# A change to a kernel

A Trainium2 kernel in raw Bass. Each change is traced through the code before it is run; then its result is given, and at the end why.

## The inputs

From the reference program:

~~~python
D_MODEL = 1024
BATCH = 1
SEQ = 1024
DEPTH = 1
SB_HEADS = 8
SB_HEAD_DIM = 64
SB_WIDTH = SB_HEADS * SB_HEAD_DIM
SB_BLOCK = 128
ML_HEADS = 4
ML_HEAD_DIM = 128
ML_WIDTH = ML_HEADS * ML_HEAD_DIM
ML_CHUNK = 64
CONV_WIDTH = 4
PEER_HEADS = 8
PEER_N_KEYS = 128
PEER_N_EXPERTS = PEER_N_KEYS * PEER_N_KEYS
PEER_QUERY_DIM = 256
PEER_HALF = PEER_QUERY_DIM // 2
PEER_TOPK = 16
PEER_TOKEN_BLOCK = 128
RMS_EPS = 1e-6
O_SB = 3 * SB_WIDTH
O_MLQK = O_SB + 2 * ML_WIDTH
O_MLV = O_MLQK + ML_WIDTH
O_MLO = O_MLV + ML_WIDTH
O_MLIF = O_MLO + 2 * ML_HEADS
IN_COLS = O_MLIF + 2 * D_MODEL
kernel_name = 'hybrid_sba_mlstm_peer'
_drawn_inputs = setup_inputs
def setup_inputs(seed: int = 0) -> dict:
    key = jax.random.key(seed)
    ks = jax.random.split(key, 18)
    f32 = jnp.float32
    nrm = lambda k, shape: jax.random.normal(k, shape, f32)
    return {
        'x': nrm(ks[0], (BATCH, SEQ, D_MODEL)),
        'norm_mix_w': 1.0 + 0.02 * nrm(ks[1], (DEPTH, D_MODEL)),
        'w_in': nrm(ks[2], (DEPTH, D_MODEL, IN_COLS)) * D_MODEL ** -0.5,
        'conv_w': nrm(ks[3], (DEPTH, CONV_WIDTH, 2 * ML_WIDTH)) * CONV_WIDTH ** -0.5,
        'conv_b': 0.02 * nrm(ks[4], (DEPTH, 2 * ML_WIDTH)),
        'b_igate': 0.1 * nrm(ks[5], (DEPTH, ML_HEADS)),
        'b_fgate': 3.0 + 3.0 * jax.random.uniform(ks[6], (DEPTH, ML_HEADS), f32),
        'mlstm_norm_w': 1.0 + 0.02 * nrm(ks[7], (DEPTH, ML_WIDTH)),
        'w_branch_sb': nrm(ks[8], (DEPTH, SB_WIDTH, D_MODEL)) * SB_WIDTH ** -0.5,
        'w_branch_ml': nrm(ks[9], (DEPTH, ML_WIDTH, D_MODEL)) * ML_WIDTH ** -0.5,
        'w_out': nrm(ks[10], (DEPTH, D_MODEL, D_MODEL)) * D_MODEL ** -0.5,
        'norm_ffn_w': 1.0 + 0.02 * nrm(ks[11], (DEPTH, D_MODEL)),
        'peer_w_query': nrm(ks[12], (DEPTH, D_MODEL, PEER_HEADS * PEER_QUERY_DIM)) * D_MODEL ** -0.5,
        'peer_keys1': nrm(ks[13], (DEPTH, PEER_HEADS, PEER_N_KEYS, PEER_HALF)) * PEER_HALF ** -0.5,
        'peer_keys2': nrm(ks[14], (DEPTH, PEER_HEADS, PEER_N_KEYS, PEER_HALF)) * PEER_HALF ** -0.5,
        'peer_u': nrm(ks[15], (DEPTH, PEER_N_EXPERTS, D_MODEL)) * D_MODEL ** -0.5,
        'peer_v': 0.5 * nrm(ks[16], (DEPTH, PEER_N_EXPERTS, D_MODEL)),
        'norm_final_w': 1.0 + 0.02 * nrm(ks[17], (D_MODEL,)),
    }
def setup_inputs(seed=0):
    import zlib
    import numpy as np
    out = dict(_drawn_inputs(seed))
    spreads = {}
    factors = {'conv_b': 3.329, 'b_igate': 8.0, 'mlstm_norm_w': 3.095, 'norm_final_w': 2.878}
    for name, (base, spread) in spreads.items():
        noise = np.random.default_rng([zlib.crc32(name.encode()), seed]).standard_normal(out[name].shape)
        drawn = base * np.exp(spread * noise) if base else spread * noise
        out[name] = __import__('jax').numpy.asarray(drawn.astype(out[name].dtype))
    for name, factor in factors.items():
        out[name] = (out[name] * factor).astype(out[name].dtype)
    return out
~~~

## The kernel

This version passes the check below. Parts that the changes do not touch are left out, as marked.

~~~python
import itertools
from contextlib import ExitStack
import numpy as np
import concourse.bass as bass
from concourse import mybir
F32 = mybir.dt.float32
I32 = mybir.dt.int32
U32 = mybir.dt.uint32
ALU = mybir.AluOpType
ACT = mybir.ActivationFunctionType
AX = mybir.AxisListType
P = 128
T = 1024
D = 1024
KD = D // P
TT = T // P
NCH = 512
EPS = 1e-6
SB_HEADS, SB_DIM = 8, 64
PAIRS = SB_HEADS // 2
ML_HEADS, ML_DIM = 4, 128
CONV = 4
PH, NKEYS, TOPK = 8, 128, 16
NSEL = PH * TOPK
QT = 2 * PH
# ... lines 26 to 31 left out
NT = 2
N = NT * P
NB = TT // NT
SBA_SCALE = float(SB_DIM) ** -0.5
# ... lines 36 to 44 stand in the diff
UNITS = PROJ1 + PROJ2[1:] + BULK + BRML + OUTP + QRY
NU = len(UNITS)
UNIT_AT = {u: n for n, u in enumerate(UNITS)}
WR = 3
def build(nc, xT, x, vecs, w_feat, w_if, w_tok, w_merge, w_out, w_query, keysT, uv, rows, out):
    ctx = ExitStack()
    with ctx:
        def sem(name):
            return ctx.enter_context(nc.semaphore(name))
        def sb(name, shape, dt=F32):
            return ctx.enter_context(nc.sbuf_tensor(name, shape, dt))
# ... lines 56 to 62 stand in the diff
        tri = sb("tri", [P, P])
        pick = sb("pick", [P, 72])
        maskm = sb("maskm", [P, N])
        sel = sb("sel", [ML_HEADS, ML_HEADS, P])
        ident4 = sb("ident4", [ML_HEADS, ML_HEADS])
        wif = sb("wif", [P, KD, 36])
        keys_sb = sb("keys_sb", [P, PAIRS, T])
        vals_sb = sb("vals_sb", [P, TT, SB_HEADS * SB_DIM])
        cmat = sb("cmat", [P, ML_HEADS, ML_DIM + 1])
# ... lines 72 to 77 left out
        wt = sb("wt", [P, WR, KD * P])
        A_SBQ = KD * N
# ... lines 80 to 91 stand in the diff
        ht = cut(0, KD * N).rearrange("p (t d) -> p t d", d=D)
        sbq = cut(A_SBQ, 4 * N).rearrange("p (h t) -> p h t", h=4)
# ... lines 94 to 109 stand in the diff
        drow = area[0:36, A_EXT + 3 * N:A_EXT + 4 * N]
        ex = cut(A_EXT + 4 * N, 2 * N)
        th = ex.rearrange("p (u t) -> p u t", u=2)
        ktok = ex
        qw = cut(A_EXT + 6 * N, N)
        sqb = qw
        pre = cut(A_EXT + 6 * N, 2 * (N + 4)).rearrange("p (u t) -> p u t", u=2)
        sgt = cut(A_EXT + 7 * N, 2 * N).rearrange("p (u t) -> p u t", u=2)
        vw = cut(A_EXT + 9 * N, NT * (ML_DIM + 1)).rearrange("p (j c) -> p j c", c=ML_DIM + 1)
# ... lines 119 to 126 stand in the diff
        HP = P // 2
        rowsb = sb("rowsb", [P, RS, 2 * D])
        early = rowsb[:, 0, :]
        rem_early = early[:, 0:4 * N].rearrange("p (u t) -> p u t", u=4)
# ... lines 131 to 140 stand in the diff
        top = sb("top", [P, PH, TOPK])
        topi = sb("topi", [P, PH, TOPK], U32)
# ... lines 143 to 149 left out
        hnrow = sb("hnrow", [P, HR, D])
        fnorm = sb("fnorm", [P, D])
        acc7 = sb("acc7", [P, D])
# ... lines 153 to 159 left out
        sum7 = sb("sum7", [P, 2])
        HQ = D // PAIRS
# ... lines 162 to 179 stand in the diff
            return X[:, n, :] if n < 4 else yacc[:, n // 2 - 2, n % 2 * NCH:(n % 2 + 1) * NCH]
        consts_set, vec_loaded, wif_loaded = sem("consts_set"), sem("vec_loaded"), sem("wif_loaded")
        N_CONST = 17
        x_done = [sem(f"x_done{b}") for b in range(8)]
        x_taken = [sem(f"x_taken{b}") for b in range(8)]
        w_loaded = [sem(f"w_loaded{u}") for u in range(WR)]
        x_loaded = [sem(f"x_loaded{t}") for t in range(NT)]
        xsq_ready, xstd_ready, scale_ready = sem("xsq_ready"), sem("xstd_ready"), sem("scale_ready")
        th_ready, rem_ready, wts_ready = sem("th_ready"), sem("rem_ready"), sem("wts_ready")
        neg_ready, ln_ready, m_ready, em_ready, exp_step = (sem(n) for n in (
            "neg_ready", "ln_ready", "m_ready", "em_ready", "exp_step"))
        conv_done, silu_th, qk_ready = sem("conv_done"), sem("silu_th"), sem("qk_ready")
        ex_ready, vw_ready, c_ready = sem("ex_ready"), sem("vw_ready"), sem("c_ready")
        q_ready, qs_ready, rinv_ready, yml_ready = sem("q_ready"), sem("qs_ready"), sem("rinv_ready"), sem("yml_ready")
        kept, mgs_ready, mg_ready = sem("kept"), sem("mgs_ready"), sem("mg_ready")
        xrow_loaded, nrow_loaded = [sem(f"xrow_loaded{t}") for t in range(NT)], sem("nrow_loaded")
# ... lines 196 to 204 stand in the diff
        h7_loaded, f7_loaded = sem("h7_loaded"), sem("f7_loaded")
        dot_done, gelu_done, wg_done, diag_done, v_done = (sem(n) for n in (
            "dot_done", "gelu_done", "wg_done", "diag_done", "v_done"))
        y7_part, sum7_ready = sem("y7_part"), sem("sum7_ready")
        y7_ready, ss7_ready, std7_ready, rs7_ready, o7_ready, o7_stored = (sem(n) for n in (
            "y7_ready", "ss7_ready", "std7_ready", "rs7_ready", "o7_ready", "o7_stored"))
# ... lines 211 to 231 left out
        def put(key, bank, signals=1):
# ... lines 233 to 284 left out
        def bank(key):
            return place[key][0]
        def ready(eng, key, part=None):
# ... lines 288 to 415 left out
        with nc.Block() as block:
            @block.sync
            def _(sp):
# ... lines 419 to 459 left out
                def mix(b):
                    if b == 0:
# ... lines 462 to 469 left out
                        sp.dma_start(fnorm[:, :], rows[1:2, :].broadcast_to([P, D])).then_inc(f7_loaded, 16)
# ... lines 471 to 505 left out
                for c in range(2):
                    sp.wait_ge(o7_ready, TT + c)
                    sp.dma_start(out[(TT - 1) * P:TT * P, c * NCH:(c + 1) * NCH],
                                 acc7[:, c * NCH:(c + 1) * NCH]).then_inc(o7_stored, 16)
                sp.wait_ge(o7_stored, (TT + 1) * 16)
            @block.tensor
            def _(pe):
# ... lines 513 to 537 left out
                def query(b, unit):
                    g, m = divmod(unit[1], 4)
                    w = weights(b, unit)
                    for f in range(4):
                        key = ("qry", b, g, f // 2)
                        at = f % 2 * N
# ... lines 544 to 573 left out
                def branch(b, unit, src):
# ... lines 575 to 577 left out
                    for f in range(2):
                        for c in range(4):
                            at = (4 * f + c) * P
# ... lines 581 to 583 left out
                def mix(b):
                    t0 = NT * b
                    for k in range(N_NORM):
                        if k == 1:
                            pe.wait_ge(scale_ready, b + 1)
                            for c in range(4):
                                vacant(pe, ("xt", b, c))
                                for f in range(2):
                                    for t in range(NT):
                                        at = f * N + t * P
# ... lines 594 to 607 left out
                    def logits(v, g):
                        hp, il = queries[v]
                        n = min(NCH, (t0 + il + 1) * P - g * NCH)
                        for h in range(2):
                            own = slice(h * SB_DIM, (h + 1) * SB_DIM)
                            vacant(pe, ("z", b, v, g, h))
                            at = bank(("z", b, v, g, h))
                            pe.matmul(B(at)[:, 0:n], sbq[own, hp, il * P:(il + 1) * P],
                                      keys_sb[own, hp, g * NCH:g * NCH + n], start=True, stop=True).then_inc(x_done[at], 1)
                    def flip(v, h, g):
# ... lines 618 to 622 left out
                        for j in range(m):
                            at = (4 * g + j) * P
# ... lines 625 to 639 left out
                    rem, left, wT, mask, span = SBA_AREA[b]
# ... lines 641 to 683 left out
                    for k in range(N_MIX):
# ... lines 685 to 739 left out
                        if AT_BML <= k < AT_BML + 4:
                            if k == AT_BML:
                                pe.wait_ge(yml_ready, (b + 1) * ML_HEADS)
                            branch(b, BRML[k - AT_BML], mlq)
                        yield
                    for k in range(N_OUT):
                        if k < KD:
                            pe.wait_ge(mg_ready, KD * b + k + 1)
                            output(b, OUTP[k])
                        yield
                    for k in range(N_HN):
                        if k == 1:
                            for t in range(NT):
                                pe.wait_ge(hn_ready, t0 + t + 1)
                                for c in range(2):
                                    key = ("hT", b, t, c)
                                    vacant(pe, key)
                                    for j in range(4):
                                        at = (4 * c + j) * P
# ... lines 759 to 761 left out
                    for k in range(N_QRY):
# ... lines 763 to 766 left out
                        if b == 0 and k == 2:
                            emptied(pe, ("qry", 0, 0, 0))
                            pe.wait_ge(kT_loaded[0], 16)
# ... lines 770 to 778 left out
                        if k >= 4 and k % 4 == 0:
# ... lines 780 to 782 left out
                            pe.wait_ge(kT_loaded[g % 2], 16 * (2 * b + g // 2 + 1))
# ... lines 784 to 791 left out
                def add_rows(i, p):
# ... lines 793 to 796 left out
                    for c in range(D // NCH):
                        if p == 0 and i > 0:
                            pe.wait_ge(y7_ready, 2 * (i - 1) + c + 1)
                        for k in (2 * p, 2 * p + 1):
                            s = k % RS
                            for r in range(2):
                                at = (r + k) % 2 * HP
# ... lines 804 to 820 left out
            def _(pool):
# ... lines 822 to 856 left out
                for i in range(TT):
                    for k in range(NSEL):
                        if i == 0 and k == 0:
                            pool.wait_ge(first_ready, 1)
                        elif i == 0 and k == TOPK:
                            pool.wait_ge(experts_ready, 1)
                        elif k % 32 == 0:
                            pool.wait_ge(experts_ready, 4 * i + k // 32 + 1)
# ... lines 865 to 871 left out
            def _(act):
# ... lines 873 to 878 left out
                def keep(key, to, src, fn=ACT.Copy, **kw):
                    ready(act, key)
                    act.activation(to, src, fn, **kw).then_inc(x_taken[bank(key)], 1)
                def load_x(b, t):
                    if t == 0:
# ... lines 884 to 897 stand in the diff
                        act.wait_ge(o7_stored, 16 * i)
                    act.dma_start(acc7[:, :], h_dram[i * P:(i + 1) * P, :]).then_inc(h7_loaded, 16)
                def store_out(i):
                    act.wait_ge(o7_ready, i + 1)
                    act.dma_start(out[i * P:(i + 1) * P, :], acc7[:, :]).then_inc(o7_stored, 16)
                def mix(b):
# ... lines 904 to 909 stand in the diff
                            act.wait_ge(xsq_ready, NT * (b + 1))
                            act.activation(ssq[:, NT:2 * NT], ssq[:, 0:NT], ACT.Sqrt, scale=1.0 / D,
                                           bias=eps[:, 0:1]).then_inc(xstd_ready, 1)
                        if k == 2:
                            if b == 0:
                                act.wait_ge(vec_loaded, 16)
                            for i in range(t0 - NT, t0):
                                if i in H_AWAY:
                                    act.wait_ge(h_stored[i], 16)
                            for c in range(KD):
                                key = ("xt", b, c // 2)
                                ready(act, key)
                                ins = act.activation(xn[:, c, :], B(bank(key))[:, c % 2 * N:(c % 2 + 1) * N], ACT.Copy,
                                                     scale=vec[:, V_NORM1 + c:V_NORM1 + c + 1])
# ... lines 924 to 938 left out
                    def shares(v, g):
                        n = min(NCH, (t0 + queries[v][1] + 1) * P - g * NCH)
# ... lines 941 to 943 left out
                        for h in range(2):
                            keep(("z", b, v, g, h), rem[:, (2 * v + h) % 4, g * NCH:g * NCH + n],
                                 B(bank(("z", b, v, g, h)))[:, 0:n], ACT.Tanh, scale=0.5 * SBA_SCALE)
                        for h in range(2):
                            emptied(act, ("z", b, v, g, h))
                            r_ = rem[:, (2 * v + h) % 4, g * NCH:g * NCH + n]
                            act.activation(r_, r_, ACT.Copy, scale=-0.5, bias=0.5).then_inc(rem_ready, 1)
                    def turn(v, h, g):
                        key = ("flip", b, v, h, g)
                        m = min(4, t0 + queries[v][1] + 1 - 4 * g)
                        if v > 0:
# ... lines 955 to 963 stand in the diff
                        if logits_at(b, k - 1):
                            shares(*logits_at(b, k - 1))
                        if values_at(b, k) is not None:
                            hp, il = queries[values_at(b, k)]
                            key = ("y", b, values_at(b, k))
                            keep(key, sbq[:, hp, il * P:(il + 1) * P], B(bank(key))[:, 0:P])
                    def proj2(k):
# ... lines 971 to 975 left out
                        if k == 6:
# ... lines 977 to 980 left out
                            act.activation(lrow, lrow, ACT.Exp, scale=-1.0).then_inc(em_ready, 1)
                        if 2 <= k < 2 + N_CONV:
                            n = k - 2
                            key = ("mlqk", b, n)
                            at = V_CONV + n * (CONV + 1) + CONV - 1
# ... lines 986 to 991 left out
                            ins = act.activation((mlq if n < 4 else mlk)[:, n % 4, :], B(bank(key))[:, 0:N], ACT.Identity,
                                                 scale=vec[:, at:at + 1], bias=vec[:, at + 1:at + 2])
# ... lines 994 to 998 left out
                        if 4 <= k < 4 + N_CONV:
# ... lines 1000 to 1004 left out
                            act.activation(th[:, n % 2, :], src[:, n % 4, :], ACT.Tanh, scale=0.5).then_inc(silu_th, 1)
# ... lines 1006 to 1022 left out
                    def load_keys(g):
                        act.dma_start(kTc[:, g % 2, :], keysT[:, 4 * g:4 * g + 4, :].rearrange("p c k -> p (c k)")
                                     ).then_inc(kT_loaded[g % 2], 16)
                    for k in range(N_MIX):
                        h, s = divmod(k, 4)
                        if 1 <= k <= len(BULK):
                            name, n = BULK[k - 1]
                            key = (name, b, n)
                            if name == "mlo":
                                keep(key, mlo[:, n, :], B(bank(key))[:, 0:N], ACT.Tanh, scale=0.5)
                            if name == "gsb":
                                if n % 2 == 0 and n >= 2:
                                    act.wait_ge(mgs_ready, 4 * b + n // 2)
                                if n % 2 == 1 and n >= 3:
# ... lines 1037 to 1043 stand in the diff
                        if h < ML_HEADS and s == 3:
                            ready(act, ("nd", b, h), 1)
                            act.activation(sqb, X[:, 1, 0:N], ACT.Square)
                            act.activation(mlq[:, h, :], X[:, 1, 0:N], ACT.Copy).then_inc(kept, 1)
                            if b < NB - 1:
# ... lines 1049 to 1057 stand in the diff
                        if k == AT_ROWS:
                            act.wait_ge(q_ready, b + 1)
                            act.activation(arow, arow, ACT.Sqrt, scale=4.0).then_inc(qs_ready, 1)
                        yield
                    for k in range(N_OUT):
                        if k == KD and b == 0:
                            act.activation(ss7[:, 1:2], eps[:, 0:1], ACT.Sqrt)
                        if k == 0:
                            act.wait_ge(yml_ready, ML_HEADS * (b + 1))
                            act.dma_start(nrow, rows[0:1, :].broadcast_to([P, D])).then_inc(nrow_loaded, 16)
                            for g in range(2):
                                load_keys(g)
                        yield
                    for k in range(N_HN):
                        for t in range(NT):
                            if k == 0:
                                emptied(act, ("o", b, 2 * t + 1))
                                if t0 + t in H_AWAY:
                                    act.dma_start(h_dram[(t0 + t) * P:(t0 + t + 1) * P, :], ht[:, t, :]
                                                  ).then_inc(h_stored[t0 + t], 16)
                                if b > 0:
                                    act.wait_ge(dot_done, (t0 - 1) * NSEL)
                                act.activation(quarters(hnrow[:, (t0 + t) % HR, :]), hrow(b, t), ACT.Square,
                                               accum_out=ssq[:, t:t + 1]).then_inc(ssq_ready, 1)
                            if k == 2:
                                for c in range(2):
                                    key = ("hT", b, t, c)
                                    keep(key, hnT[:, 4 * c:4 * c + 4, t * P:(t + 1) * P],
                                         B(bank(key)).rearrange("p (k t) -> p k t", k=4))
                        if k == 0:
                            act.wait_ge(ssq_ready, t0 + NT)
                            act.activation(ssq[:, NT:2 * NT], ssq[:, 0:NT], ACT.Sqrt, scale=1.0 / D,
                                           bias=eps[:, 0:1]).then_inc(std_ready, 1)
                        yield
                    for k in range(N_QRY):
# ... lines 1093 to 1101 stand in the diff
                            load_x(b + 1, (k - 7) // 2)
                        if b == 0 and k == 2:
                            key = ("qry", 0, 0, 0)
                            keep(key, qT[:, 0:2, :], X[:, 0, :].rearrange("p (c t) -> p c t", c=2))
                            keep(("sc0", 0), wide[:, 0:2 * P], X[:, 0, 0:2 * P])
                        if k >= 4 and k % 4 == 0:
                            g = k // 4 - 1
                            ready(act, ("qry", b, g, 1))
                            for f in range(1 if (b, g) == (0, 0) else 0, 2):
                                key = ("qry", b, g, f)
# ... lines 1112 to 1119 stand in the diff
                                    if b > 0:
                                        act.wait_ge(experts_ready, 4 * (t0 - 1) + 4)
# ... lines 1122 to 1131 stand in the diff
                    if (i, first) == (0, 0):
                        act.wait_ge(first_ready, 1)
                    else:
                        act.wait_ge(experts_ready, 4 * i + (first + count) // 2)
# ... lines 1136 to 1140 left out
                def spread(i, p):
                    if i == 0 and p % 16 == 0:
                        act.wait_ge(gate_step, 3 * (p // 16) + (6 if p > 0 else 3))
                    elif i == 0 and p == 8:
                        act.wait_ge(gate_step, 6)
                    elif i == 1 and p % 16 == 0:
# ... lines 1147 to 1150 left out
                    for k in (2 * p, 2 * p + 1):
                        s = k % RS
                        act.activation(wg[:, s:s + 1], gmt[:, s:s + 1], ACT.Copy,
                                       scale=gate[:, i % 2, k:k + 1]).then_inc(wg_done, 1)
# ... lines 1155 to 1159 left out
                def norm(i):
                    act.wait_ge(y7_ready, 2 * (i + 1))
                    act.activation(wide[:, 0:D], acc7[:, :], ACT.Square, accum_out=ss7[:, 0:1]).then_inc(ss7_ready, 1)
                    act.wait_ge(ss7_ready, i + 1)
                    act.activation(ss7[:, 1:2], ss7[:, 0:1], ACT.Sqrt, scale=1.0 / D, bias=eps[:, 0:1]).then_inc(std7_ready, 1)
# ... lines 1165 to 1174 left out
                for i in range(TT):
                    for p in range(PP):
# ... lines 1177 to 1179 left out
                            norm(i - 1)
                        if i > 0 and p == 7:
# ... lines 1182 to 1190 stand in the diff
                        if i * PP + p in GATES_AT:
                            gates(*GATES[GATES_AT[i * PP + p]][1:])
                        if 1 < i + 1 < TT and p == PP - 2:
                            gates(i + 1, 0, PH)
                act.activation(ss7[:, 1:2], eps[:, 0:1], ACT.Sqrt)
                for c in range(2):
                    act.wait_ge(y7_ready, 2 * (TT - 1) + c + 1)
                    act.activation(wide[:, c * NCH:(c + 1) * NCH], acc7[:, c * NCH:(c + 1) * NCH], ACT.Square,
                                   accum_out=sum7[:, c:c + 1]).then_inc(sum7_ready, 1)
                    if c == 0:
                        act.wait_ge(sum7_ready, 1)
                        act.activation(ss7[:, 0:1], sum7[:, 0:1], ACT.Identity, scale=1.0 / D, bias=eps[:, 0:1]).then_inc(sum7_ready, 1)
                act.wait_ge(sum7_ready, 3)
                act.activation(ss7[:, 1:2], sum7[:, 1:2], ACT.Sqrt, scale=1.0 / D, bias=ss7[:, 0:1]).then_inc(std7_ready, 1)
            @block.vector
            def _(dve):
# ... lines 1207 to 1212 left out
                def mix(b):
                    t0 = NT * b
# ... lines 1215 to 1223 left out
                    rem, left, wT, mask, span = SBA_AREA[b]
                    for k in range(N_PROJ1):
                        if k == 0:
                            dve.wait_ge(xsq_ready, NT * (b + 1))
                            dve.memset(mask[:, span - (t0 + NT) * P:span - P], 0.0)
                            mark(dve.tensor_copy(mask[:, span - P:span], tri[:, :]))
                        yield
                    def scan(v, h):
                        m = (t0 + queries[v][1] + 1) * P
                        r_ = rem[:, (2 * v + h) % 4, :]
                        g_ = key_groups(b)
                        before = sum(2 * NV * key_groups(c) for c in range(b))
# ... lines 1236 to 1238 left out
                        mark(dve.tensor_tensor_scan(left[:, span - m:span][:, ::-1], r_[:, 0:m][:, ::-1],
                                                    mask[:, span - m:span][:, ::-1], 1.0, ALU.mult, ALU.max))
                        settle()
                        dve.tensor_tensor(r_[:, 0:m], left[:, span - m + 1:span + 1], left[:, span - m:span],
                                          ALU.subtract).then_inc(wts_ready, 1)
# ... lines 1244 to 1252 stand in the diff
                            scan(v, h)
                    def conv(n):
                        key = ("mlqk", b, n)
                        dst = (mlq if n < 4 else mlk)[:, n % 4, :]
                        emptied(dve, key)
                        for lag in range(CONV - 1, 0, -1):
                            at = V_CONV + n * (CONV + 1) + CONV - 1 - lag
                            lo = lag if b == 0 else 0
                            ins = dve.scalar_tensor_tensor(dst[:, lo:N], pre[:, n % 2, 4 - lag + lo:4 - lag + N], vec[:, at:at + 1],
                                                           dst[:, lo:N], ALU.mult, ALU.add)
# ... lines 1263 to 1266 left out
                    def proj2(k):
                        if k == 1:
# ... lines 1269 to 1271 left out
                            dve.tensor_scalar(arow, pk[0:ML_HEADS, 0:N], vec[0:ML_HEADS, V_BI:V_BI + 1], None,
                                              ALU.add).then_inc(x_taken[0], 1)
# ... lines 1274 to 1299 left out
                        if 5 <= k < 5 + N_CONV:
# ... lines 1301 to 1304 left out
                            dve.scalar_tensor_tensor(dst, th[:, n % 2, :], 1.0, dst, ALU.add, ALU.mult).then_inc(qk_ready, 1)
# ... lines 1306 to 1318 left out
                    def merge_sb(n):
                        emptied(dve, ("gsb", b, n))
                        key = ("bsb", b, n // 2)
                        at = n % 2 * N
# ... lines 1323 to 1328 left out
                    for k in range(N_MIX):
# ... lines 1330 to 1355 left out
                        if 1 <= h <= ML_HEADS and s == 0:
# ... lines 1357 to 1367 left out
                            if b < NB - 1:
# ... lines 1369 to 1376 left out
                                dve.tensor_copy(nvec[:, e, e:e + 1], cmat[:, e, ML_DIM:ML_DIM + 1]).then_inc(c_ready, 1)
                        if 2 <= k < len(BULK) + 2 and BULK[k - 2][0] == "gsb":
                            merge_sb(BULK[k - 2][1])
                        if k == AT_ROWS:
# ... lines 1381 to 1389 left out
                            dve.tensor_tensor(arow, arow, frow, ALU.add).then_inc(q_ready, 1)
# ... lines 1391 to 1393 left out
                        if k == AT_ROWS + 3:
# ... lines 1395 to 1401 left out
                            for e in range(ML_HEADS):
                                emptied(dve, ("rb", b, e // 2))
                                emptied(dve, ("mlo", b, e))
                                dve.scalar_tensor_tensor(mlq[:, e, :], mlo[:, e, :], 1.0, mlq[:, e, :], ALU.add,
                                                         ALU.mult).then_inc(yml_ready, 1)
                        if k > AT_BML:
                            j = k - AT_BML - 1
                            key = ("bml", b, j)
                            ready(dve, key)
# ... lines 1411 to 1417 stand in the diff
                            for n in (2 * j, 2 * j + 1):
                                if n % 2 == 0:
# ... lines 1420 to 1432 stand in the diff
                                dve.scalar_tensor_tensor(own, quarters(X[:, n, :]), 0.5, own, ALU.mult, ALU.add).then_inc(x_taken[n], 1)
                        yield
                    for k in range(N_HN):
                        if k == 1:
# ... lines 1437 to 1440 left out
                            for t in range(NT):
                                dve.scalar_tensor_tensor(quarters(hnrow[:, (t0 + t) % HR, :]), hrow(b, t), ssq[:, t:t + 1],
                                                         quarters(nrow), ALU.mult, ALU.mult).then_inc(hn_ready, 1)
# ... lines 1444 to 1454 left out
                def top_parts(i, first, count):
                    heads = range(first, first + count)
                    halves = [(h, f) for h in heads for f in range(2)]
                    own = slice(TOPK * first, TOPK * (first + count))
                    sc, cand, eq = sc_tile(i)
# ... lines 1460 to 1469 stand in the diff
                    mark7(last)
                    after_marks()
                    for n, (h, f) in enumerate(halves):
                        dve.max_index(i16[:, h, f, 0:8], v16[:, h, f, 0:8], sc[:, 2 * h + f, :])
                        last = dve.match_replace(sc[:, 2 * h + f, :], v16[:, h, f, 0:8], sc[:, 2 * h + f, :], NEG)
# ... lines 1475 to 1479 left out
                    for h, f in halves:
                        last = dve.max(v16[:, h, f, 8:16], sc[:, 2 * h + f, :])
# ... lines 1482 to 1540 left out
                def gates(i, first, count):
# ... lines 1542 to 1545 left out
                    dve.tensor_reduce(gs[:, heads], g3, AX.X, ALU.add).then_inc(gate_step, 1)
# ... lines 1547 to 1551 left out
                def dot(i, k):
# ... lines 1553 to 1559 left out
                    dve.tensor_tensor_reduce(rowsb[:, s, 0:D], rowsb[:, s, 0:D], hnrow[:, i % HR, :], 1.0, 0.0,
                                             ALU.mult, ALU.add, dots[:, s:s + 1]).then_inc(dot_done, 1)
                def residual(i):
                    if i in H_AWAY:
                        dve.wait_ge(h7_loaded, H_AWAY.index(i) * 16 + 16)
# ... lines 1565 to 1567 left out
                    for c in range(D // NCH):
                        at = slice(c * NCH, (c + 1) * NCH)
                        h_ = quarters(acc7[:, at]) if i in H_AWAY else hrow(i // NT, i % NT)[:, 2 * c:2 * c + 2, :]
                        dve.tensor_tensor(quarters(acc7[:, at]), h_, quarters(yacc[:, 0, at]), ALU.add).then_inc(y7_part, 1)
                    for c in range(D // NCH):
                        at = slice(c * NCH, (c + 1) * NCH)
# ... lines 1574 to 1613 left out
                dve.wait_ge(std7_ready, TT)
                dve.reciprocal(sum7[:, 0:1], ss7[:, 1:2]).then_inc(rs7_ready, 1)
                dve.wait_ge(rs7_ready, TT)
                for c in range(2):
                    at = slice(c * NCH, (c + 1) * NCH)
# ... lines 1619 to 1664 left out
~~~

## The check

Each version is built for the chip and then run in the instruction-level simulator with its race detector on. The run must end, and the outputs must be finite and agree with the reference within bounds. A version can fail by a data race, a semaphore race, a deadlock, NaN or inf, wrong values, a read of memory that it has not written, or a refusal by the build. The simulator fills memory that was never written with NaN and refuses most reads of bytes that still belong to an earlier tile.

## Change 1, to the kernel above

~~~diff
--- before.py
+++ after.py
@@ -36,9 +36,10 @@
 QK_SCALE = 0.25 * float(ML_DIM) ** -0.5
 PROJ1 = [("sbk", n) for n in range(4)] + [("sbq", n) for n in range(4)] + [("sbv", n) for n in range(4)]
 PROJ2 = [("if", 0)] + [("mlqk", n) for n in range(8)] + [("mlv", n) for n in range(4)]
-BULK = [("mlo", n) for n in range(4)]
+BULK = []
 for _j in range(4):
-    BULK += [("bsb", _j), ("gsb", 2 * _j), ("gsb", 2 * _j + 1), ("gml", 2 * _j), ("gml", 2 * _j + 1)]
+    BULK += [("bsb", _j), ("gsb", 2 * _j), ("gsb", 2 * _j + 1), ("mlo", _j)]
+BULK += [("gml", n) for n in range(KD)]
 BRML = [("bml", n) for n in range(4)]
 OUTP = [("out", n) for n in range(KD)]
 QRY = [("qry", n) for n in range(QT)]
@@ -56,7 +57,6 @@
         def ps(name, shape, dt=F32):
             return ctx.enter_context(nc.psum_tensor(name, shape, dt))
         h_dram = nc.dram_tensor("h_scratch", (T, D), F32)
-        sc_dram = nc.dram_tensor("sc_scratch", (TT, P, QT * NKEYS), F32)
         vec = sb("vec", [P, N_VEC])
         eps = sb("eps", [P, 1])
         ident = sb("ident", [P, P])
@@ -80,12 +80,13 @@
         A_MLQ = A_SBQ + 4 * N
         A_MLK = A_MLQ + 4 * N
         A_MLV = A_MLK + 4 * N
-        A_MLO = A_MLV + 4 * N
-        A_GML = A_MLO + 4 * N
-        A_MG = A_GML + KD * N
+        A_MG = A_MLV + 4 * N
         A_EXT = A_MG + KD * N
-        NX = 9 * N + 2 * (ML_DIM + 1)
-        area = sb("area", [P, A_EXT + NX])
+        A_REM = A_MLQ
+        A_LEFT = A_REM + 4 * T
+        A_WT = A_LEFT + T + 8
+        A_MASK = A_WT + 2 * T
+        area = sb("area", [P, max(A_EXT + 9 * N + NT * (ML_DIM + 1), A_MASK + T)])
         def cut(at, width):
             return area[:, at:at + width]
         xn = cut(0, KD * N).rearrange("p (k t) -> p k t", k=KD)
@@ -94,16 +95,17 @@
         mlq = cut(A_MLQ, 4 * N).rearrange("p (h t) -> p h t", h=4)
         mlk = cut(A_MLK, 4 * N).rearrange("p (h t) -> p h t", h=4)
         mlv = cut(A_MLV, 4 * N).rearrange("p (t c) -> p t c", t=NT)
-        mlo = cut(A_MLO, 4 * N).rearrange("p (h t) -> p h t", h=4)
-        gml = cut(A_GML, KD * N).rearrange("p (k t) -> p k t", k=KD)
+        mlo = mlk
+        def gml(n):
+            return cut((A_MLV if n < 4 else A_MLK) + n % 4 * N, N)
         mgT = cut(A_MG, KD * N).rearrange("p (k t) -> p k t", k=KD)
         hnT = mgT
         xr = cut(A_SBQ, NT * D).rearrange("p (t d) -> p t d", t=NT)
         sq = cut(A_EXT, NT * D).rearrange("p (t d) -> p t d", t=NT)
-        scale1 = cut(A_EXT + NT * D, NT * P).rearrange("p (t c) -> p t c", t=NT)
-        rem = cut(A_MLQ, 4 * T).rearrange("p (u t) -> p u t", u=4)
-        left = cut(A_MLQ + 4 * T, T + 8)
-        wT = cut(A_MLQ + 5 * T + 8, 2 * T).rearrange("p (u t) -> p u t", u=2)
+        scale1 = cut(A_MG, NT * P).rearrange("p (t c) -> p t c", t=NT)
+        rem = cut(A_REM, 4 * T).rearrange("p (u t) -> p u t", u=4)
+        left = cut(A_LEFT, T + 8)
+        wT = cut(A_WT, 2 * T).rearrange("p (u t) -> p u t", u=2)
         arow = area[0:ML_HEADS, A_EXT:A_EXT + N]
         frow = area[0:ML_HEADS, A_EXT + N:A_EXT + 2 * N]
         lrow = area[0:ML_HEADS, A_EXT + 2 * N:A_EXT + 3 * N]
@@ -119,8 +121,7 @@
         NEX = N + P
         nrow = cut(A_EXT, D)
         qT = cut(A_MLK, 4 * N).rearrange("p (c t) -> p c t", c=4)
-        scst = cut(A_GML, 4 * N).rearrange("p (u k) -> p u k", u=2)
-        kTc = cut(A_MLO, 4 * N).rearrange("p (u k) -> p u k", u=2)
+        kTc = cut(A_EXT + 4 * N, 4 * N).rearrange("p (u k) -> p u k", u=2)
         RS = 8
         HR = 3
         PP = NSEL // 2
@@ -131,10 +132,11 @@
         wT_early = early[:, 4 * N:6 * N].rearrange("p (u t) -> p u t", u=2)
         left_early = early[:, 6 * N:7 * N + 8]
         mask_early = rowsb[:, 1, 0:N]
-        mask = cut(A_EXT, T)
+        mask = cut(A_MASK, T)
         SBA_AREA = [(rem_early, left_early, wT_early, mask_early, N)] + [(rem, left, wT, mask, T)] * (NB - 1)
         sc = sb("sc", [P, QT, NKEYS])
         wide = sc[:, :, :].rearrange("p q k -> p (q k)")
+        odd = sb("odd", [P, QT * NKEYS])[:, :]
         v16 = sb("v16", [P, PH, 2, TOPK])
         i16 = sb("i16", [P, PH, 2, TOPK], U32)
         i16f = sb("i16f", [P, PH, 2, TOPK])
@@ -162,18 +164,18 @@
         def hrow(b, t):
             if b == 0:
                 return keys_sb[:, :, (NT + t) * N:(NT + t + 1) * N]
+            if (b, t) in H_VALS:
+                return vals_sb[:, TT - 2:TT, :].rearrange("p t (a c) -> p (t a) c", c=HQ)
             return ht[:, t, :].rearrange("p (a c) -> p a c", c=HQ)
         def quarters(ap):
             return ap.rearrange("p (a c) -> p a c", c=HQ)
         H_HERE = (0, NB - 1)
-        H_AWAY = [i for i in range(TT) if i // NT not in H_HERE]
-        sc_own = {1: vals_sb[:, TT // 2:TT, :].rearrange("p t c -> p (t c)"), TT - 1: cut(A_GML, KD * N)}
+        H_VALS = ((1, 0),)
+        H_AWAY = [i for i in range(TT) if i // NT not in H_HERE and (i // NT, i % NT) not in H_VALS]
         def sc_tile(i):
-            flat = sc_own[i] if i in sc_own else wide
+            flat = odd if i % NT == 1 else wide
             return (flat.rearrange("p (q k) -> p q k", k=NKEYS), flat.rearrange("p (h c) -> p h c", h=PH),
                     flat.rearrange("p (n a) -> p n a", a=TOPK))
-        def sc_blocks(b):
-            return sum(1 for c in range(b) if NT * c + 1 not in sc_own)
         X = ps("mixp", [P, 4, NCH])
         yacc = ps("yacc", [P, 2, D])
         def B(n):
@@ -196,9 +198,7 @@
         ssq_ready, std_ready, hn_ready = sem("ssq_ready"), sem("std_ready"), sem("hn_ready")
         h_stored = [sem(f"h_stored{i}") for i in range(TT)]
         kT_loaded = [sem(f"kT_loaded{u}") for u in range(2)]
-        sc_stored = [sem(f"sc_stored{u}") for u in range(2)]
         mix_step, act_step = sem("mix_step"), sem("act_step")
-        sc_loaded = [sem(f"sc_loaded{g}") for g in range(4)]
         io_set, first_ready = sem("io_set"), sem("first_ready")
         k_step, experts_ready, gexp_done, gate_step = (sem(n) for n in ("k_step", "experts_ready", "gexp_done", "gate_step"))
         row_loaded = [sem(f"row_loaded{s}") for s in range(RS)]
@@ -884,14 +884,6 @@
                         for n in range(NT):
                             ready(act, ("hT", b - 1, n, 1))
                     act.dma_start(xr[:, t, :], x[(NT * b + t) * P:(NT * b + t + 1) * P, :]).then_inc(x_loaded[t], 16)
-                def load_scores(i, g):
-                    b = i // NT
-                    act.wait_ge(experts_ready, 4 * (i - 1) + g + 1)
-                    if i > 1 and g == 0:
-                        act.wait_ge(ss7_ready, i - 1)
-                    act.wait_ge(sc_stored[g % 2], 16 * (2 * sc_blocks(b) + g // 2 + 1))
-                    act.dma_start(sc[:, 4 * g:4 * g + 4, :].rearrange("p q k -> p (q k)"),
-                                 sc_dram[i][:, 4 * g * NKEYS:4 * (g + 1) * NKEYS]).then_inc(sc_loaded[g], 16)
                 def load_h(i):
                     act.wait_ge(h_stored[i], 16)
                     if i > 0:
@@ -904,6 +896,9 @@
                     t0 = NT * b
                     for k in range(N_NORM):
                         if k == 0:
+                            if b > 0:
+                                for u in range(2):
+                                    act.wait_ge(kT_loaded[u], 32 * b)
                             for t in range(NT):
                                 act.wait_ge(x_loaded[t], 16 * (b + 1))
                                 act.activation(sq[:, t, :], xr[:, t, :], ACT.Square, accum_out=ssq[:, t:t + 1]).then_inc(xsq_ready, 1)
@@ -955,9 +950,6 @@
                             ready(act, ("y", b, v - 1))
                         keep(key, wT[:, h, g * NCH:g * NCH + m * P], B(bank(key))[:, 0:m * P])
                     rem, left, wT, mask, span = SBA_AREA[b]
-                    if sc_blocks(b) > 0:
-                        for u in range(2):
-                            act.wait_ge(sc_stored[u], 16 * 2 * sc_blocks(b))
                     def sba(k):
                         for v, h, g in flips_at(b, k - 1):
                             turn(v, h, g)
@@ -1037,7 +1029,9 @@
                                     emptied(act, ("bsb", b, n // 2 - 1))
                                 keep(key, sgt[:, n % 2, :], B(bank(key))[:, 0:N], ACT.Tanh, scale=0.5)
                             if name == "gml":
-                                keep(key, gml[:, n, :], B(bank(key))[:, 0:N], ACT.Tanh, scale=0.5)
+                                if n == 4:
+                                    act.wait_ge(yml_ready, ML_HEADS * (b + 1))
+                                keep(key, gml(n), B(bank(key))[:, 0:N], ACT.Tanh, scale=0.5)
                         if h < ML_HEADS and s == 1:
                             emptied(act, ("mw", b, h))
                             act.activation(ex[:, 0:NEX], ex[:, 0:NEX], ACT.Exp, scale=-1.0).then_inc(ex_ready, 1)
@@ -1049,9 +1043,9 @@
                                 ready(act, ("kc", b, h), 1)
                                 act.activation(ktok[:, 0:N], X[:, 0, 0:N], ACT.Copy).then_inc(kept, 1)
                         if k == len(BULK):
-                            if b == 0:
+                            if b < 2:
                                 for t in range(NT):
-                                    act.dma_start(hrow(b, t), quarters(x[t * P:(t + 1) * P, :])).then_inc(xrow_loaded[t], 16)
+                                    act.dma_start(hrow(b, t), quarters(x[(t0 + t) * P:(t0 + t + 1) * P, :])).then_inc(xrow_loaded[t], 16)
                             else:
                                 act.dma_start(ht[:, :, :], x[b * N:(b + 1) * N, :].rearrange("(t p) d -> p t d", p=P)
                                               ).then_inc(xrow_loaded[0], 16)
@@ -1093,9 +1087,6 @@
                         if k >= 6 and k % 4 == 2:
                             g = (k - 6) // 4
                             emptied(act, ("sc", b, g, 1))
-                            if t0 + 1 not in sc_own:
-                                act.dma_start(sc_dram[t0 + 1][:, g * NCH:(g + 1) * NCH], scst[:, g % 2, :]
-                                              ).then_inc(sc_stored[g % 2], 16)
                             if g < 2:
                                 load_keys(g + 2)
                         if k in (7, 9) and b + 1 < NB:
@@ -1112,8 +1103,6 @@
                                 keep(key, qT[:, 2 * f:2 * f + 2, :], B(bank(key)).rearrange("p (c t) -> p c t", c=2))
                         if k >= 5 and k % 4 == 1:
                             g = k // 4 - 1
-                            if t0 + 1 not in sc_own and 2 * sc_blocks(b) + g // 2 > 0:
-                                act.wait_ge(sc_stored[g % 2], 16 * (2 * sc_blocks(b) + g // 2))
                             for t in range(NT):
                                 key = ("sc", b, g, t)
                                 if t == 0:
@@ -1122,10 +1111,8 @@
                                         act.wait_ge(ss7_ready, t0 - 1)
                                     lo = 2 * P if (b, g) == (0, 0) else 0
                                     keep(key, wide[:, g * NCH + lo:(g + 1) * NCH], B(bank(key))[:, lo:NCH])
-                                elif t0 + 1 in sc_own:
-                                    keep(key, sc_own[t0 + 1][:, g * NCH:(g + 1) * NCH], B(bank(key)))
                                 else:
-                                    keep(key, scst[:, g % 2, :], B(bank(key)))
+                                    keep(key, odd[:, g * NCH:(g + 1) * NCH], B(bank(key)))
                         yield
                 def gates(i, first, count):
                     own = slice(TOPK * first, TOPK * (first + count))
@@ -1182,9 +1169,6 @@
                             store_out(i - 1)
                         if p == 20 and i in H_AWAY:
                             load_h(i)
-                        if i > 0 and i % NT == 0 and p == 12 and i + 1 not in sc_own:
-                            for g in range(4):
-                                load_scores(i + 1, g)
                         for b in range(NB):
                             for _n in range(steps[i * PP + p][b]):
                                 next(later[b], None)
@@ -1244,9 +1228,6 @@
                     def sba(k):
                         if k == 0:
                             ready(dve, ("sbv", b, NT - 1))
-                            if sc_blocks(b) > 0:
-                                for u in range(2):
-                                    dve.wait_ge(sc_stored[u], 16 * 2 * sc_blocks(b))
                             mark(dve.memset(left[:, span:span + 1], 1.0))
                             settle()
                         for v, h in scans_at(b, k):
@@ -1411,7 +1392,7 @@
                             for n in (2 * j, 2 * j + 1):
                                 emptied(dve, ("gml", b, n))
                                 at = n % 2 * N
-                                ins = dve.scalar_tensor_tensor(gml[:, n, :], gml[:, n, :], 1.0, B(bank(key))[:, at:at + N],
+                                ins = dve.scalar_tensor_tensor(gml(n), gml(n), 1.0, B(bank(key))[:, at:at + N],
                                                                ALU.add, ALU.mult)
                             ins.then_inc(x_taken[bank(key)], 1)
                             emptied(dve, key)
@@ -1420,13 +1401,13 @@
                                     dve.wait_ge(mgs_ready, 4 * b + j + 1)
                                 else:
                                     emptied(dve, ("bsb", b, j))
-                                dve.tensor_tensor(mgT[:, n, :], mgT[:, n, :], gml[:, n, :], ALU.add).then_inc(mg_ready, 1)
+                                dve.tensor_tensor(mgT[:, n, :], mgT[:, n, :], gml(n), ALU.add).then_inc(mg_ready, 1)
                         yield
                     for k in range(N_OUT):
                         if k == KD:
                             dve.wait_ge(xrow_loaded[0], 16 * (b + 1))
-                            if b == 0:
-                                dve.wait_ge(xrow_loaded[1], 16)
+                            if b < 2:
+                                dve.wait_ge(xrow_loaded[1], 16 * (b + 1))
                             ready(dve, ("o", b, 3))
                             for n in range(4):
                                 own = hrow(b, n // 2)[:, n % 2 * 2:n % 2 * 2 + 2, :]
@@ -1460,10 +1441,8 @@
                     g = first // 2
                     if (i, first, count) == (0, 0, 1):
                         emptied(dve, ("sc0", 0))
-                    elif i % NT == 0 or i in sc_own:
+                    else:
                         emptied(dve, ("sc", i // NT, g, i % NT))
-                    else:
-                        dve.wait_ge(sc_loaded[g], 16 * (sc_blocks(i // NT) + 1))
                     after_marks()
                     for h, f in halves:
                         last = dve.max(v16[:, h, f, 0:8], sc[:, 2 * h + f, :])
~~~

### Trace

1. Hunks in order.
 - BULK reordered: `bsb,gsb,gsb,mlo` four times, then eight `gml`. The length is 4·4+8 = 24, as before (4+20).
 - `sc_dram` removed.
 - Area offsets change. `mlo` becomes `mlk`, `gml(n)` goes into mlv (n<4) or mlk, and `scale1` moves to A_MG.
 - `kTc` moves to A_EXT+4N, `mask` to A_MASK, `scst` goes, `odd` is added.
 - `hrow(1,0)` moves to vals_sb, so H_AWAY shrinks.
 - `sc_stored`, `sc_loaded`, `load_scores` and their waits are removed.
 - ACT gains a `kT_loaded` wait in norm and a `yml_ready` wait at gml 4.
 - x rows load per tile for b<2.
 - `top_parts` waits on `emptied` for every tile.

2. Offsets, with N=256 and T=1024:
 - sbq 2048, mlq 3072, mlk 4096, mlv 5120, mgT 6144–8192, A_EXT 8192.
 - rem 3072–7168, left 7168–8200, wT 8200–10248, mask 10248–11272.
 - arow to drow and nrow 8192–9216, ex/th/ktok 9216–9728, kTc 9216–10240, pre 9728–10248, sgt 9984–10496, vw 10496–10754.
 
 The area is max(10754, 11272) = 11272 columns against 11264+2562 = 13826. That saves 2554 columns and `odd` takes 2048, so SBUF use falls.

3. Does `mlo` in mlk overwrite keys still in use? mlo j is BULK index 4j+3, kept by ACT at k=4j+4 (4, 8, 12, 16). Head j occupies k=4j to 4j+3. At s==3 ACT executes `ready(act, ("nd", b, h), 1)` and, for b<3, `ready(act, ("kc", b, h), 1)`. PE matmuls complete in program order according to the Trainium skill's TensorE page, so the score and transpose reads of mlk[j] precede the keep. The last trip (k=16, j=3) follows k=15 likewise.

4. Does `gml(0..3)` overwrite values? They are kept at k=17 to 20, after head 3's `nd` wait at k=15. vw feeds PE, so its DVE read of mlv precedes that product. The code that builds vw is left out. The visible order (head at 12–15, cmat update at k=16, gml 0 gated by PE) leaves no printed read afterwards.

5. Does `gml(4..7)` overwrite mlo before its use? ACT at n==4, k=21, waits for `yml_ready` 4(b+1). DVE increments that four times per block, each increment on the op that reads `mlo[:, e, :]`. All four reads are complete, so this overwrite is ordered.

6. Can that wait deadlock? yml is produced at DVE step AT_ROWS+3 and needs `qs_ready` from ACT at AT_ROWS. So AT_ROWS must not come after ACT's k=21. Its value is left out. Head 3 ends at k=15 and its cmat step is k=16, so the rows can start just after. The mlo keeps that DVE needs end at k=16, and the merge of gsb 7 (index 14) is at DVE k=16. The printed lines show no cycle; this remains a residual risk.

7. Consumers of gml: DVE multiplies `gml(n)` by bml and adds it to mgT, with `emptied(dve, ("gml", b, n))` in front. qT then reuses mlk in the query phase, after PE output, which waits for `mg_ready`. That orders it.

8. kTc at 9216–10240: `load_keys(0)` and `load_keys(1)` are issued at N_OUT k=0 after `yml_ready` 4(b+1).
 - sgt's last read is merge n=7 on DVE, earlier than yml.
 - ex, ktok and sqb feed head products that precede the rows.
 - pre was consumed by conv in proj2.

 nrow ends at 9216, exactly where kTc starts, so the two DMAs do not overlap.

9. The next block's `sq` (8192–10240) overwrites kTc. Each semaphore gets two loads per block, so at the start of block b it holds 32b: 32, 64, 96, matching `act.wait_ge(kT_loaded[u], 32 * b)`. PE reads of kTc end with the sc products, which ACT itself kept at query k=17. Both accesses are closed.

10. scale1 at 6144–6400 lies over hnT. It depends on `xstd_ready` for the new block, which ACT signals after keeping the final scores; PE's hnT reads came earlier. rem[3] covers scale1 later, after ACT has evacuated the xt products that read it.

11. wT now covers arow, th and pre. Is a PE read of wT still open when proj2 writes them? ACT keeps each y with `keep(key, sbq[:, hp, ...])`, which waits for the PE product that read wT. DVE's arow follows the PE "if" product. The loops that join sba to proj2 are left out; the early buffers for b=0 suggest that later blocks run them in sequence. left's extra columns 8192–8199 overlap sq, complete by `xsq_ready`. mask starts at 10248, where pre and wT end, and its memset hits only old sgt/vw.

12. `odd`: the first read for odd tiles follows `emptied(dve, ("sc", b, g, 1))`, after ACT's keep. For overwriting, the t==0 branch first waits for `experts_ready` 4(t0-1)+4, so the previous odd tile's selection is done. `sc_tile` gives candidates and equality scratch in the same buffer, consumed before that signal. Both tiles have separate full-width buffers, so the DRAM round trip and its waits lose their purpose: scst and the reload of wide are gone. norm's scratch write to `wide` still follows the selections, since ACT runs `gates(t0, ...)` earlier.

13. `hrow(1,0)` is vals_sb tiles 6 and 7: [P,2,512] becomes [P,4,256] with uniform stride. Block 1 attends to tiles 0–3 and block 2 to 0–5, so nothing reads tiles 6–7 as values before block 3 writes them. Could block 3's sbv overwrite h of tile 2 before `residual(2)`? In block 2's query (t0=4) ACT executes `act.wait_ge(ss7_ready, t0 - 1)`, value 3, meaning norms 0–2 ran. Norm 2 waits for `y7_ready` 6, after residual 2. Block 3's projection is later on ACT, so this closes.

14. H_AWAY = [3,4,5]. `H_AWAY.index(i) * 16 + 16` gives 16, 32, 48 in load order; the norm waits test the same list. Row loads: semaphore 0 reaches 16, 32, 48, 64 against 16(b+1); semaphore 1 reaches 16, 32 against the b<2 wait. ht is filled at k=24, after gml 7 was kept, so PE's xn reads are over. The residual's wait on acc7 for tiles that stay on chip is in omitted lines, and tile 1 already took that path.

15. Weighing: no printed line gives a fault. The riskiest new access is gml 4 over mlo, closed by `act.wait_ge(yml_ready, ML_HEADS * (b + 1))`; its placement relative to AT_ROWS is the main remaining chance of a deadlock, then wT over the proj2 scratch as a race. The forecast is that the version passes.

Verdict before the run: it passes the check (chance of passing: 75 in 100).

### Result

The version failed with a data race.

~~~text
RaceCondition: Single-core race (core 0)
READ(area) without proper synchronization with prior op WRITE(area) which is Activation instruction #229, but this READ is only synchronized with Activation instructions through #227.
Prior Instruction I-14534 : ACT Activation wait:S[x_loaded1]>=32 out=[dt.float32@area_set+9216:[[11272, 128], [1, 1024]], dt.float32@ssq_set+1:[[4, 128], [1, 1]]] in=[dt.float32@area_set+3072:[[11272, 128], [1, 1024]], 0, 1, 0] func=ActivationFunctionType.Square  update:S[xsq_ready]++1
Current Instruction I-1765 :  PE Matmult wait:S[x_taken2]>=18 out=[dt.float32@mixp_set+1024:[[2048, 128], [1, 128]]] in=[dt.float32@area_set+9728:[[11272, 128], [1, 128]], dt.float32@area_set+4096:[[11272, 128], [1, 128]]] start_tensor_calc=True stop_tensor_calc=True tile_size=(128, 128) tile_position=(0, 0) 
~~~

## Trying a fix

The ACT write is block 1's Square of `xr` tile 1 (`x_loaded1`>=32) into `sq`, 9216 to 10240. The PE read takes 128 columns at 9728, `kTc[:, 1]`, against `qT` at 4096: block 0's group 3 score product, as the Square first waited for the second load. The change moved `kTc` under `sq`. `kT_loaded` proves arrival, not reading, and this norm starts before ACT keeps those scores. A repair can separate keys and `sq`. `A_MLV` is free once DVE has read `gml(0)` to `gml(3)`, which `mg_ready` at `KD * b + 4` proves; a wait on the scores in the norm could stall the interleaved engines. `scale1` over `hnT` rests on the same assumed order, so it gets its own 256 columns.

~~~diff
--- before.py
+++ after.py
@@ -87,5 +87,5 @@
         A_WT = A_LEFT + T + 8
         A_MASK = A_WT + 2 * T
-        area = sb("area", [P, max(A_EXT + 9 * N + NT * (ML_DIM + 1), A_MASK + T)])
+        area = sb("area", [P, max(A_EXT + 9 * N + NT * (ML_DIM + 1), A_MASK + T + NT * P)])
         def cut(at, width):
             return area[:, at:at + width]
@@ -103,5 +103,5 @@
         xr = cut(A_SBQ, NT * D).rearrange("p (t d) -> p t d", t=NT)
         sq = cut(A_EXT, NT * D).rearrange("p (t d) -> p t d", t=NT)
-        scale1 = cut(A_MG, NT * P).rearrange("p (t c) -> p t c", t=NT)
+        scale1 = cut(A_MASK + T, NT * P).rearrange("p (t c) -> p t c", t=NT)
         rem = cut(A_REM, 4 * T).rearrange("p (u t) -> p u t", u=4)
         left = cut(A_LEFT, T + 8)
@@ -122,5 +122,5 @@
         nrow = cut(A_EXT, D)
         qT = cut(A_MLK, 4 * N).rearrange("p (c t) -> p c t", c=4)
-        kTc = cut(A_EXT + 4 * N, 4 * N).rearrange("p (u k) -> p u k", u=2)
+        kTc = cut(A_MLV, 4 * N).rearrange("p (u k) -> p u k", u=2)
         RS = 8
         HR = 3
@@ -1060,4 +1060,5 @@
                             act.wait_ge(yml_ready, ML_HEADS * (b + 1))
                             act.dma_start(nrow, rows[0:1, :].broadcast_to([P, D])).then_inc(nrow_loaded, 16)
+                            act.wait_ge(mg_ready, KD * b + 4)
                             for g in range(2):
                                 load_keys(g)
~~~

The keys now lie at 5120 to 6144, clear of `sq`, `xr` and `qT`; the next block's `rem` reaches them only after its projections. The new wait needs four merge steps whose `gml` tiles ACT has already kept, so no cycle is visible. `area` grows to 11528 columns, and with `odd` it makes 13576 against 13826 before the change. The remaining risk is a hidden second fault in a later block, likely `wT` over the proj2 scratch. Chance of passing: 77 in 100.

The patched version passed the check.

The run confirms that the patched lines pass for every block in the simulator; the patched version was not run on a chip. The patch cures the fault: keys and `sq` no longer share bytes, and `mg_ready` orders the loads after the `gml(0)` to `gml(3)` reads. It gives up 256 columns, and the first two key loads of a block now also wait for four merge steps. The norm's `kT_loaded` wait is left without a purpose. That a score wait could stall is a guess at left-out lines, and the `scale1` move was not tested alone.

## Why change 1 failed

The deciding rule is that a load semaphore reports arrival and releases both engines: for b = 1, `act.wait_ge(kT_loaded[u], 32 * b)` and PE's wait for g = 3 of block 0, `16 * (2 * b + g // 2 + 1)` with b = 0, ask for the same count, 32, so nothing makes ACT wait for PE's read. Before the change `kTc` stood at A_MLO, columns 6144–7167, and `sq` at 11264, so no order was needed.

A chip could be harmed: the Trainium skill's architecture page says engines run in parallel and synchronize only through semaphores. Where the squares land first, the scores use them as keys.

The trace in hindsight. Step 9 went wrong: "PE reads of kTc end with the sc products, which ACT itself kept at query k=17." It assumed that block 1's norm follows block 0's whole query on ACT. The printed lines show otherwise possible: `load_x(b + 1, (k - 7) // 2)` prefetches at query k = 7 and 9, and the `later[b]` loop advances blocks by separate `steps` counts. The wait that step 9 counted would have been redundant had ACT kept those scores first.

Step 10 used the same assumption for `scale1` over `hnT`: its claim that ACT signals `xstd_ready` "after keeping the final scores" is false between blocks 0 and 1, since that keep would have ordered the squares after PE's read. A second race there is not shown: the scores that raced needed `qT`, which ACT kept after PE's query products and before the squares, so between blocks 0 and 1 the `hnT` reads were over. For the later blocks the printed lines do not settle it; the patched version puts `scale1` in columns of its own behind `mask`. Step 13's "Block 3's projection is later on ACT" does hold: block 3's norm needs the rows that ACT loads at k = 7 and 9 of block 2's query, after the `ss7_ready` wait at k = 5.

To carry over. When a change lays a DMA-loaded buffer over scratch of the next block, find what orders the overwrite after the consumer's completion, by a wait or through a chain of waits and program order, because a load-complete wait covers only arrival. Do not assume that blocks run one after another where separate generators are stepped.
